# A change to a kernel

A Trainium2 kernel in raw Bass. Each change is traced through the code before it is run; then its result is given, and at the end why.

## The inputs

From the reference program:

~~~python
D_MODEL = 1024
BATCH = 1
SEQ = 128
DEPTH = 1
DEC_BATCH = 1
DEC_SEQ = 512
PAST_LEN = 128
GRID_W = 64
N_HEADS_M = 8
HEAD_DIM_M = 128
D_MLSTM = N_HEADS_M * HEAD_DIM_M
CHUNK = 64
POOL_WINDOWS = (2, 4, 8, 16)
N_POOL_GROUPS = 4
POOL_GROUP_DIM = 128
D_POOL = N_POOL_GROUPS * POOL_GROUP_DIM
N_EXPERT_GROUPS = 4
EXPERTS_PER_GROUP = 4
N_EXPERTS = N_EXPERT_GROUPS * EXPERTS_PER_GROUP
D_EXPERT = 512
TOP_K_IN_GROUP = 2
IN_SPLITS = (D_MLSTM, D_MLSTM, D_MLSTM, D_MLSTM, 4 * N_HEADS_M, D_POOL, D_MODEL, D_MODEL)
D_IN = 4 * D_MLSTM + 4 * N_HEADS_M + D_POOL + 2 * D_MODEL
GATE_OFFSET = 4 * D_MLSTM
EPS = 1e-6
NEG = -1e30
kernel_name = "hybrid_mlstm_pool_hiermoe_diffusion_step"
~~~

The reference program's inputs, by name, type and shape:

~~~text
x_prompt: float32 [1, 128, 1024]
x_sample: float32 [1, 512, 1024]
state_C: float32 [1, 1, 2, 8, 128, 128]
state_n: float32 [1, 1, 2, 8, 128]
state_m: float32 [1, 1, 2, 8]
c: float32 [1, 1024]
c_ctx: float32 [1024]
w_mod: float32 [1, 1024, 6144]
b_mod: float32 [1, 6144]
g_norm1: float32 [1, 1024]
w_in: float32 [1, 1024, 6688]
b_in: float32 [1, 6688]
gn_gain: float32 [1, 1024]
w_pool_grp: float32 [1, 4, 128, 128]
pool_scale: float32 [1, 512]
w_proj_a: float32 [1, 1024, 1024]
w_proj_b: float32 [1, 512, 1024]
w_out: float32 [1, 1024, 1024]
g_norm2: float32 [1, 1024]
w_router_grp: float32 [1, 1024, 4]
b_router_grp: float32 [1, 4]
w_router_exp: float32 [1, 1024, 4, 4]
b_router_exp: float32 [1, 4, 4]
w_exp_gate: float32 [1, 16, 1024, 512]
w_exp_up: float32 [1, 16, 1024, 512]
w_exp_down: float32 [1, 16, 512, 1024]
g_final: float32 [1024]
~~~

## The kernel

This version passes the check below. Parts that the changes do not touch are left out, as marked.

~~~python
import concourse.bass as bass
from concourse import mybir
from contextlib import ExitStack
import numpy as np
F32 = mybir.dt.float32
F32R = mybir.dt.float32r
I32 = mybir.dt.int32
ALU = mybir.AluOpType
ACT = mybir.ActivationFunctionType
AX = mybir.AxisListType.X
P = 128
D = 1024
KT = D // P
TC, TL = 128, 512
T = TC + TL
NT = T // P
NL = TL // P
HALF = T // 2
H = 8
# ... lines 20 to 27 left out
CH = 2048
NRAW = 4
EG, EE = 4, 4
NE = EG * EE
DE = 512
FT = DE // P
SLOTS = 128
# ... lines 35 to 37 left out
ERAW, ESPL = 4, 3
# ... lines 39 to 44 left out
N_O, N_G, N_B, N_A, N_OUT = 4, 8, 2, 4, 4
# ... lines 46 to 50 left out
AT_O = AT_MOD2 + N_MOD2
AT_G = AT_O + N_O
AT_B = AT_G + N_G
AT_A = AT_B + N_B
AT_OUT = AT_A + N_A
C_ID, C_ONE, C_FWD, C_BWD, C_STRICT, C_IOTA, C_NEGF, C_NEGB = (P * i for i in range(8))
# ... lines 57 to 61 left out
C_END = C_EPS + 1
# ... lines 63 to 65 left out
        self.eng, self.sem, self.base, self.n = eng, sem, 0, 0
    def on(self, ins):
        ins.then_inc(self.sem, 1)
        self.n += 1
    def wait(self):
        self.eng.wait_ge(self.sem, self.base + self.n)
    def do(self, ins):
        self.on(ins)
        self.wait()
    def enter(self, base):
        self.base, self.n = base, 0
def layer_kernel(nc, x_d, c_d, wst_d, wg_d, bg_d, col_d, wpool_d, wr_d, br_d, st_d, m0_d, cst_d,
                 rcnt_d, wexp_d, y_d, so_d, mo_d):
    ctx = ExitStack()
    with ctx:
        base = -(-nc.sbuf_base // 32) * 32
        ctx.enter_context(nc.sbuf_tensor("arena", [P, 207 * 256], F32))
        def at(name, kib, shape, dt=F32):
            return nc.alloc_sbuf_tensor_at(name, shape, dt, offset=base + int(kib * 1024))
        def sem(name):
            return ctx.enter_context(nc.semaphore(name))
        cst = at("cst", 0, [P, C_END])
        ident, ones = cst[:, C_ID:C_ID + P], cst[:, C_ONE:C_ONE + P]
        iota = cst[:, C_IOTA:C_IOTA + P]
        eps = cst[:, C_EPS:C_EPS + 1]
        col = at("col", 4.25, [P, W_END])
        mod = at("mod", 4.875, [P, 48, 2])
        gain = at("gain", 5.25, [P, KT, 2])
# ... lines 94 to 108 left out
        wr = at("wr", 7.25, [P, KT, EG + NE])
        br = at("br", 7.875, [P, EG + NE])
        raw = [at(f"raw{s}", 8 + 8 * s, [P, CH]) for s in range(NRAW)]
        whi = [at(f"whi{s}", 40 + 16 * s, [P, CH], F32R) for s in range(2)]
        wlo = [at(f"wlo{s}", 48 + 16 * s, [P, CH], F32R) for s in range(2)]
        hhi = at("hhi", 72, [P, KT, T], F32R)
        hlo = at("hlo", 92, [P, KT, T], F32R)
        hn = at("hn", 112, [P, KT, T])
# ... lines 117 to 121 left out
        TMP = 182.75
# ... lines 123 to 134 left out
        S = at("S", 51, [P, 20 * P])
# ... lines 136 to 146 left out
        TH = at("TH", 132, [P, 2 * KT, T])
# ... lines 148 to 154 left out
        mgh = at("mgh", 112, [P, KT, T], F32R)
        mgl = at("mgl", TMP, [P, KT, T], F32R)
        xres = at("xres", 132, [P, KT, T])
# ... lines 158 to 164 stand in the diff
        selT = at("selT", 61, [P, 2, T], F32R)
        th = at("th", 66, [P, DE])
        act_ = at("act", 68, [P, DE])
        aTh = at("aTh", 70, [P, FT, SLOTS], F32R)
# ... lines 169 to 173 left out
        tkh = at("tkh", 152, [P, NT, D], F32R)
        tkl = at("tkl", 172, [P, NT, D], F32R)
        wtok = at("wtok", 195, [P, NT, NE])
        rank = at("rank", 195.5, [P, NT, NE + 2])
        RT = 196
        lg = at("lg", RT, [P, NT, EG + NE])
        r5 = at("r5", RT + 0.5, [P, 12, NT])
        goh = at("goh", RT + 1, [P, NT, EG])
        les = at("les", RT + 1.125, [P, NT, EE])
        o1 = at("o1", RT + 1.25, [P, NT, EE])
        o2 = at("o2", RT + 1.375, [P, NT, EE])
# ... lines 185 to 192 stand in the diff
            return ps[:, 2 * (e % 4):2 * (e % 4) + 2, 0:HALF]
        def halves(ap):
            return ap.rearrange("p (a n) -> p a n", a=2)
        def f32(t):
            return t.bitcast(F32)
        d_const, d_x, d_st, d_pool, d_wp, d_xr = (sem(n) for n in (
            "d_const", "d_x", "d_st", "d_pool", "d_wp", "d_xr"))
        raw_full = [sem(f"raw_full{s}") for s in range(NRAW)]
        raw_free = [sem(f"raw_free{s}") for s in range(NRAW)]
        hi_ready = sem("hi_ready")
        blk_ready, blk_free = sem("blk_ready"), sem("blk_free")
        s_csil, s_sq, s_ssq, s_rstd, s_hn, s_hhi, s_hlo = (sem(n) for n in (
            "s_csil", "s_sq", "s_ssq", "s_rstd", "s_hn", "s_hhi", "s_hlo"))
        s_wgh, s_wgl, s_gps, s_gate, s_lsg, s_grow, s_gtok = (sem(n) for n in (
            "s_wgh", "s_wgl", "s_gps", "s_gate", "s_lsg", "s_grow", "s_gtok"))
        s_init, s_mrow, s_modT = sem("s_init"), sem("s_mrow"), sem("s_modT")
        s_pick, s_qst, s_kst, s_m, s_kw, s_sc, s_sev, s_tdg, s_exp, s_p, s_pv, s_nm = (
            sem(n) for n in ("s_pick", "s_qst", "s_kst", "s_m", "s_kw", "s_sc", "s_sev", "s_tdg",
                             "s_exp", "s_p", "s_pv", "s_nm"))
        m_free, qc5_free, qc1_free, pv6_free, pv7_free = (sem(n) for n in (
            "m_free", "qc5_free", "qc1_free", "pv6_free", "pv7_free"))
        s_o, s_hd, s_yh, s_yl = (sem(n) for n in ("s_o", "s_hd", "s_yh", "s_yl"))
        s_pool, s_ybh, s_mg, s_mgh, s_mgl, s_xr = (sem(n) for n in (
            "s_pool", "s_ybh", "s_mg", "s_mgh", "s_mgl", "s_xr"))
        s_sq2, s_ssq2, s_rs2, s_h2, s_lg, s_ex, s_am, s_rk, s_tkp, s_tk, s_tkl, s_cnt = (sem(n) for n in (
            "s_sq2", "s_ssq2", "s_rs2", "s_h2", "s_lg", "s_ex", "s_am", "s_rk", "s_tkp", "s_tk",
            "s_tkl", "s_cnt"))
        e_full = [sem(f"e_full{s}") for s in range(ERAW)]
        e_free = [sem(f"e_free{s}") for s in range(ERAW)]
        e_hi, e_mm = sem("e_hi"), sem("e_mm")
        e_th, e_act, e_sel, e_selp, e_selT, e_cmb, e_add, e_gat, e_aTp = (sem(n) for n in (
            "e_th", "e_act", "e_sel", "e_selp", "e_selT", "e_cmb", "e_add", "e_gat", "e_aTp"))
# ... lines 225 to 230 stand in the diff
        v_head, v_item, a_head = sem("dve_head_steps"), sem("dve_item_steps"), sem("act_loop_steps")
        block = ctx.enter_context(nc.Block())
        E_V, E_G8, E_U, E_O, E_Y, E_TH, E_PL, E_B, E_A, E_OUT, E_END = (
            16, 32, 33, 37, 45, 53, 69, 73, 81, 89, 97)
        CV, CU, CO, CTH, CB, CA, COUT = 8, 12, 14, 18, 26, 28, 32
# ... lines 236 to 239 left out
        def _(sp):
# ... lines 241 to 246 left out
            for s in range(NRAW):
                sp.sem_inc(raw_free[s], 1)
            for s in range(ERAW):
                sp.sem_inc(e_free[s], 1)
# ... lines 251 to 254 left out
            sp.wait_ge(blk_ready, E_OUT)
            for s in range(ERAW):
                if s == ERAW - 1:
                    sp.wait_ge(blk_ready, E_END)
                sp.dma_start(eraw[s][:, :], wexp_d[0, s, :, :]).then_inc(e_full[s], 16)
# ... lines 260 to 273 left out
        @block.gpsimd
        def _(gp):
# ... lines 276 to 281 stand in the diff
            def pick_rows(h):
                for d in range(2):
                    row = cst[0:R16, bass.ds(h + (C_ID + d * H), 1)]
                    gp.tensor_tensor(pick[d][:, :], ones[0:R16, :], row.broadcast_to([R16, P]),
# ... lines 286 to 290 left out
            gp.wait_ge(pv7_free, 1 + 3 * H)
# ... lines 292 to 295 left out
            gp.wait_ge(s_nm, H)
            gp.wait_ge(d_pool, 16)
            for g, w in enumerate(WIN):
# ... lines 299 to 339 left out
                st.do(gp.tensor_tensor(CP[1 - src][:, 0:TC], cs, rcnt[:, g, 0:TC], ALU.mult))
                st.do(gp.tensor_tensor(U[:, g, 0:TC], CP[1 - src][:, 0:TC], U[:, g, 0:TC],
                                       ALU.subtract))
            gp.dma_start(wpool[:, :, :], wpool_d).then_inc(d_wp, 16)
# ... lines 344 to 354 stand in the diff
            act.sem_inc(blk_free, 4)
            st = Steps(act, a_steps)
            def split_hi(slot, use, p):
                act.wait_ge(raw_full[slot], (use + 1) * 16)
                act.activation(whi[p][:, :], raw[slot][:, :], ACT.Copy).then_inc(hi_ready, 1)
            def inv_rms(out, in_, n, sem_):
                st.do(act.activation(out, in_, ACT.Ln, bias=eps, scale=1.0 / n))
                act.activation(out, out, ACT.Exp, scale=-0.5).then_inc(sem_, 1)
            act.wait_ge(d_const, 16 * N_SMALL)
            act.activation(csil[:, :, 2:4], cin[:, :, :], ACT.Tanh, scale=0.5).then_inc(s_csil, 1)
            act.activation(wgh[:, :, :], wgr[:, :, :], ACT.Copy).then_inc(s_wgh, 1)
            act.wait_ge(d_x, 16)
            for k in range(KT):
                act.activation(hn[:, k, :], xT[:, k, :], ACT.Square).then_inc(s_sq, 1)
            act.wait_ge(s_ssq, 1)
# ... lines 370 to 380 left out
            act.activation(halves(gI[:, :]), ps[0:R16, 6:8, 0:HALF], ACT.Identity,
                           bias=bg[0:R16, :]).then_inc(s_gate, 1)
            act.activation(halves(gF[:, :]), ps[32:32 + R16, 6:8, 0:HALF], ACT.Identity,
                           bias=bg[32:32 + R16, :]).then_inc(s_gate, 1)
# ... lines 385 to 388 left out
            with act.Fori(0, N_QK // NRAW) as i:
                for j in range(NRAW):
                    split_hi((j + 1) % NRAW, i + AT_QK // NRAW + (j + 1) // NRAW, (j + 1) % 2)
                    for b in range(2):
                        e = 2 * j + b
                        act.wait_ge(blk_ready, i * 8 + e + 1)
                        act.activation(halves(QK[:, i * 8 + e, :]), pair(e), ACT.Identity,
                                       bias=col[:, bass.ds(i * 8 + e + B_IN, 1)])\
# ... lines 397 to 404 left out
            for v in range(H):
# ... lines 406 to 409 left out
                act.activation(halves(vst[v % 2][:, :]), pair(e), ACT.Identity,
                               bias=col[:, 16 + v:17 + v]).then_inc(blk_free, 1)
# ... lines 412 to 427 left out
            for j in range(N_U):
# ... lines 429 to 431 left out
                for b in range(2):
                    e = E_U + 2 * j + b
                    act.wait_ge(blk_ready, e + 1)
                    act.activation(halves(U[:, 2 * j + b, :]), pair(e), ACT.Identity,
                                   bias=col[:, 24 + 2 * j + b:25 + 2 * j + b]).then_inc(blk_free, 1)
            act.wait_ge(s_gtok, 1)
            def scores_weights(i, hp, last=False):
                h, dg, off = i * 2 + hp, DG[hp], OFF[hp]
                def off_exp(d, j, o, t0, n):
                    act.activation(off[d][:, o:o + n], ps[:, 2 + d, t0:t0 + n], ACT.Exp,
                                   bias=a_tok[:, j + 1, bass.ds(h + d * H, 1)])
# ... lines 443 to 460 left out
                for d in range(2):
                    act.activation(kw[hp][d][:, :], ps[:, 4, 2 * P:3 * P], ACT.Copy,
                                   scale=ws_tok[:, bass.ds(h + d * H, 1)]).then_inc(s_kw, 1)
# ... lines 464 to 466 left out
                if not last:
                    act.activation(kst[:, :], QK[:, h + (H + 1), :], ACT.Copy).then_inc(s_kst, 1)
            def final_state(i, hp):
                h = i * 2 + hp
                act.wait_ge(s_pv, h * 6 + 6)
                act.activation(stC[:, :, h, :], ps[:, 7, 0:2 * V1].rearrange(
                    "p (d n) -> p d n", n=V1), ACT.Copy).then_inc(pv7_free, 1)
            def mod_row(i, hp):
                c1 = AT_MOD2 + 2 * hp + 1
                act.wait_ge(raw_free[c1 % NRAW], i + c1 // NRAW + 2)
                act.activation(mrow[:, :], ps[0:4, 0, 0:2 * P], ACT.Copy).then_inc(s_mrow, 1)
            act.activation(kst[:, :], QK[:, H, :], ACT.Copy).then_inc(s_kst, 1)
# ... lines 479 to 486 left out
                mod_row(i + 1, 0)
            i = H // 2 - 1
# ... lines 489 to 497 stand in the diff
                for b in range(2):
                    e, f = E_O + 2 * j + b, 2 * j + b
                    act.wait_ge(blk_ready, e + 1)
                    act.activation(halves(O[:, f, :]), pair(e), ACT.Tanh, scale=0.5,
                                   bias=col[:, 28 + f:29 + f]).then_inc(blk_free, 1)
# ... lines 503 to 506 left out
            with act.Fori(0, N_G // NRAW) as i:
                for j in range(NRAW):
                    c = AT_G + j + 1
                    split_hi(c % NRAW, i + c // NRAW, (j + 1) % 2)
                    for b in range(2):
                        f = 2 * j + b
                        act.wait_ge(blk_ready, i * 8 + E_TH + f + 1)
                        act.activation(halves(TH[:, i * 8 + f, :]), pair(E_TH + f), ACT.Tanh,
                                       scale=0.5, bias=col[:, bass.ds(i * 8 + 36 + f, 1)])\
                           .then_inc(blk_free, 1)
            for g in range(NG):
                act.wait_ge(blk_ready, E_PL + g + 1)
                act.activation(halves(ybh[:, g, :]), pair(E_PL + g), ACT.Copy,
                               scale=col[:, P_S + g:P_S + g + 1]).then_inc(s_ybh, 1)
            split_hi((AT_B + 1) % NRAW, (AT_B + 1) // NRAW, 1)
            for k in range(KT):
                act.activation(hhi[:, k, :], Y[:, k, :], ACT.Copy, scale=half_gn[:, k:k + 1])\
                   .then_inc(s_yh, 1)
# ... lines 525 to 538 stand in the diff
            def expert_hi(c, n=0, used=True):
                act.wait_ge(e_full[c % ERAW], (n * (ECH // ERAW) + c // ERAW + 1) * 16)
                if used:
# ... lines 542 to 561 stand in the diff
                               ps[:, 4 + 2 * a:6 + 2 * a, :], ACT.Copy).then_inc(e_xgh, 1)
            def tanh_gate(x, n):
                act.wait_ge(e_mm, n * ECH + 4 * x + 4)
                act.activation(th[:, :], ps[:, 0, :], ACT.Tanh, scale=0.5).then_inc(e_th, 1)
            def act_hi(x, n):
                act.wait_ge(e_aTp, n * 2 + x + 1)
                act.activation(aTh[:, :, :].rearrange("p f n -> p (f n)"), ps[:, 0, :],
                               ACT.Copy).then_inc(e_aTh, 1)
            def out_hi(x, n):
# ... lines 571 to 573 left out
                act.activation(yh[:, x, :].rearrange("p (a n) -> p a n", a=2), ps[:, 2:4, :],
                               ACT.Copy, scale=wslot[:, x:x + 1]).then_inc(e_yh, 1)
# ... lines 576 to 613 left out
        def _(dve):
            st = Steps(dve, v_steps)
            def split_lo(slot, p, ci):
                dve.wait_ge(hi_ready, ci + 1)
                dve.tensor_tensor(wlo[p][:, :], raw[slot][:, :], f32(whi[p][:, :]), ALU.subtract)\
                   .then_inc(raw_free[slot], 1)
            def by(ap, shape):
                return ap.broadcast_to(shape)
# ... lines 622 to 648 left out
            def modulate(dst, src, k, shift):
                return [dve.tensor_scalar(dst[:, k, a:b], src[:, k, a:b], gain[:, k, c:c + 1],
                                          mod[:, shift + k, c:c + 1], ALU.mult, ALU.add)
                        for c, a, b in ((0, 0, TC), (1, TC, T))]
# ... lines 653 to 720 left out
            def products(i, hp):
                h, dg, off = i * 2 + hp, DG[hp], OFF[hp]
                dve.wait_ge(s_sev, h * 5 + 5)
                for d in range(2):
# ... lines 725 to 728 left out
                    ins = dve.tensor_tensor(diag, diag, S[:, :].rearrange(
# ... lines 730 to 733 left out
                    for j in (range(0, 3), range(1, 4))[d]:
                        o = (OFF_F, OFF_B)[d][j - d]
                        t0, n = ((j + 1) * P, (3 - j) * P) if d == 0 else (0, j * P)
                        ins = dve.tensor_tensor(off[d][:, o:o + n], off[d][:, o:o + n],
# ... lines 738 to 760 left out
            def outputs(i, hp, last=False):
# ... lines 762 to 778 left out
                if not last:
                    dve.tensor_copy(qst[:, :], QK[:, h + 1, TC:T]).then_inc(s_qst, 1)
                assert hs.n == HEAD_STEPS, hs.n
            dve.tensor_copy(qst[:, :], QK[:, 0, TC:T]).then_inc(s_qst, 1)
# ... lines 783 to 791 left out
            i = H // 2 - 1
            exponents(i, 1)
            numerators(i, 0)
            products(i, 1)
# ... lines 796 to 804 stand in the diff
            for t in range(NT):
                hv = Vt[:, t, :, 0:DH]
                st.do(dve.tensor_tensor(tmp, hv, hv, ALU.mult))
                ins = dve.tensor_reduce(hss[:, t, :], tmp, AX, ALU.add)
                if t < NT - 1:
                    st.do(ins)
                else:
                    ins.then_inc(s_hd, 1)
# ... lines 813 to 820 left out
            for k in range(KT):
                e = E_Y + k
                dve.wait_ge(blk_free, 4 + E_Y)
                dve.wait_ge(blk_ready, e + 1)
# ... lines 825 to 832 left out
            for g in range(NG):
                dve.wait_ge(s_ybh, g + 1)
                dve.scalar_tensor_tensor(halves(ybl[:, g, :]), pair(E_PL + g),
                                         col[:, P_S + g:P_S + g + 1], halves(f32(ybh[:, g, :])),
                                         ALU.mult, ALU.subtract).then_inc(blk_free, 1)
            split_lo((AT_B + 1) % NRAW, 1, CB + 1)
            for k in range(KT):
                dve.wait_ge(s_yh, k + 1)
                dve.scalar_tensor_tensor(hlo[:, k, :], Y[:, k, :], half_gn[:, k:k + 1],
                                         f32(hhi[:, k, :]), ALU.mult, ALU.subtract).then_inc(s_yl, 1)
                e = E_B + k
                dve.wait_ge(blk_ready, e + 1)
# ... lines 845 to 851 left out
            for k in range(KT):
                e = E_A + k
                dve.wait_ge(blk_free, 4 + E_B + k + 1)
                dve.wait_ge(blk_ready, e + 1)
                dve.scalar_tensor_tensor(halves(TH[:, KT + k, :]), halves(TH[:, KT + k, :]), 1.0,
                                         pair(e), ALU.add, ALU.mult).then_inc(blk_free, 1)
                dve.wait_ge(blk_free, 4 + e + 1)
                dve.tensor_tensor(TH[:, k, :], TH[:, k, :], TH[:, KT + k, :], ALU.add)\
# ... lines 860 to 870 stand in the diff
                e = E_OUT + k
                dve.wait_ge(blk_ready, e + 1)
                pa, pb = ps[:, 2 * (e % 4), :], ps[:, 2 * (e % 4) + 1, :]
                for j, (c, src, a, b) in enumerate(((0, pa[:, 0:TC], 0, TC),
# ... lines 875 to 879 left out
                dve.sem_inc(blk_free, 1)
                dve.sem_inc(s_xr, 1)
                if k in (0, 2):
                    ci = COUT + 2 + k // 2
                    split_lo((AT_OUT + 2 + k // 2) % NRAW, ci % 2, ci)
            def expert_lo(c, n=0):
                dve.wait_ge(e_hi, n * ECH + c + 1)
                dve.tensor_tensor(elo[c % ESPL][:, :], eraw[c % ERAW][:, :],
                                  f32(ehi[c % ESPL][:, :]), ALU.subtract)\
                   .then_inc(e_free[c % ERAW], 1)
# ... lines 890 to 903 stand in the diff
            def first_max(out, vals, mx):
                st.do(dve.tensor_tensor(t5[:, :, :], vals, over(mx, 4), ALU.is_equal))
                wt = cst[:, C_WT:C_WT + 4 * NT].rearrange("p (t n) -> p t n", n=4)
# ... lines 907 to 914 stand in the diff
            dve.tensor_tensor(t4[:, :, :], gl, over(gm, EG), ALU.subtract).then_inc(s_ex, 1)
            first_max(goh[:, :, :], gl, gm)
            le = lg[:, :, EG:].rearrange("p t (g e) -> p t g e", g=EG)
            st.do(dve.tensor_tensor(t16[:, :, :, :], le, by(goh[:, :, :].unsqueeze(3),
# ... lines 919 to 925 left out
            st.do(dve.tensor_reduce(v2, les[:, :, :], AX, ALU.max))
            dve.tensor_tensor(ed, v2, v1, ALU.subtract).then_inc(s_ex, 1)
            first_max(o2[:, :, :], les[:, :, :], v2)
# ... lines 929 to 938 stand in the diff
            st.do(dve.tensor_scalar(wa, wa, 0.5, None, ALU.mult))
            st.do(dve.tensor_tensor(wb, wa, ed, ALU.mult))
            st.on(dve.tensor_tensor(o1[:, :, :], o1[:, :, :], over(wa, EE), ALU.mult))
            st.do(dve.tensor_tensor(o2[:, :, :], o2[:, :, :], over(wb, EE), ALU.mult))
            st.do(dve.tensor_tensor(o1[:, :, :], o1[:, :, :], o2[:, :, :], ALU.add))
# ... lines 944 to 972 stand in the diff
                          for x in (xgh, xgl))
                dve.tensor_tensor(lo, ps[:, 4 + 2 * a:6 + 2 * a, :], f32(hi), ALU.subtract)\
                   .then_inc(e_xgl, 1)
# ... lines 976 to 991 left out
            def act_lo(x, n):
                dve.wait_ge(e_aTh, n * 2 + x + 1)
                dve.tensor_tensor(aTl[:, :, :].rearrange("p f n -> p (f n)"), ps[:, 0, :],
                                  f32(aTh[:, :, :]).rearrange("p f n -> p (f n)"),
                                  ALU.subtract).then_inc(e_aTl, 1)
            def out_lo(x, n):
                dve.wait_ge(e_yh, n * 2 + 3 + x)
                dve.scalar_tensor_tensor(yl[:, x, :].rearrange("p (a n) -> p a n", a=2),
# ... lines 1000 to 1006 stand in the diff
            rounds = dve.value_load(rounds_i[0:1, 0:1], min_val=1, max_val=ROUNDS)
            with dve.Fori(0, rounds) as r:
# ... lines 1009 to 1042 left out
            for k in range(KT):
                dve.scalar_tensor_tensor(yout[:, k, :], xres[:, k, :], col[:, G_F + k:G_F + k + 1],
                                         rs2[:, :], ALU.mult, ALU.mult).then_inc(s_yo, 1)
        @block.tensor
        def _(pe):
            def mm(out, lhsT, rhs, start, stop):
                return nc.tensor.matmul(out, lhsT, rhs, start=start, stop=stop)
            def three(groups, lh, ll, rh, rl, start, stop):
                for l, r, a, b in ((lh, rh, start, False), (lh, rl, False, False),
                                   (ll, rh, False, stop)):
                    for out, cut in groups:
                        last = mm(out, l, cut(r), a, b)
# ... lines 1055 to 1074 stand in the diff
                    last = mm(out, csil[:, k, 2 - 2 * c2:6 - 2 * c2],
# ... lines 1076 to 1081 stand in the diff
                q = c // 2
# ... lines 1083 to 1094 stand in the diff
                                           ident[0:4, 0:4])
            last.then_inc(s_modT, 1)
            pe.wait_ge(s_wgl, 1)
# ... lines 1098 to 1107 left out
            def v_rows(v, e):
# ... lines 1109 to 1114 left out
                last.then_inc(blk_ready, 1)
# ... lines 1116 to 1164 left out
            def values(i, hp, last=False):
# ... lines 1166 to 1184 left out
                for b in range(2):
                    ins = mm(ps[:, 5, 4 * b:4 * b + 4], mrow[:, b * P:(b + 1) * P], ident[0:4, 0:4],
# ... lines 1187 to 1205 left out
                for d in range(2):
                    ins = mm(ps[:, 7, d * V1:(d + 1) * V1], kw[hp][d][:, :], Vt[:, 0, h, :],
# ... lines 1208 to 1233 left out
            for k in range(H):
# ... lines 1235 to 1241 left out
                last.then_inc(blk_ready, 1)
# ... lines 1243 to 1247 left out
            for g in range(NG):
# ... lines 1249 to 1253 left out
                last.then_inc(blk_ready, 1)
            pe.wait_ge(blk_free, 4 + E_B)
            for j in range(N_B):
                dense(AT_B + j, j % 2, E_B + 4 * j, rh=ybh, rl=ybl, kt=NG)
# ... lines 1258 to 1279 stand in the diff
                for k in range(KT):
# ... lines 1281 to 1297 stand in the diff
                    for t in range(NT):
                        for src in (tkh, tkl):
                            last = mm(out, src[:, t, k * P:(k + 1) * P], sel[:, t, :],
# ... lines 1301 to 1318 left out
            def chunk(c, n):
                pe.wait_ge(e_free[c % ERAW], n * (ECH // ERAW) + c // ERAW + 2)
# ... lines 1321 to 1326 stand in the diff
                        last = three([(ps[:, c // 2, :], lambda w, k=k: w[:, k * DE:(k + 1) * DE])],
                                     xgh[:, kk, x * SLOTS:(x + 1) * SLOTS],
                                     xgl[:, kk, x * SLOTS:(x + 1) * SLOTS], hi, lo,
# ... lines 1330 to 1348 left out
            pe.wait_ge(s_tkl, NT)
            pe.wait_ge(e_sel, 1)
            gather()
            pe.wait_ge(s_cnt, 1)
            rounds = pe.value_load(rounds_i[0:1, 0:1], min_val=1, max_val=ROUNDS)
# ... lines 1354 to 1360 stand in the diff
                        combine(n * KT, k)
                    inner_T(0, n)
# ... lines 1363 to 1378 left out
                    pe.wait_ge(e_sel, n + 2)
# ... lines 1380 to 1383 left out
                    down(1, n)
            pe.wait_ge(e_xgl, rounds * (NPAIR * 2) + 2)
# ... lines 1386 to 1397 stand in the diff
    c[:, C_ID:C_ID + P] = r == q
    c[:, C_ONE:C_ONE + P] = 1
    c[:, C_STRICT:C_STRICT + P] = r < q
# ... lines 1401 to 1416 left out
def _layout(i):
# ... lines 1418 to 1441 left out
    wr = np.concatenate([i["w_router_grp"][0], i["w_router_exp"][0].reshape(D, NE)], 1)
    br = np.concatenate([i["b_router_grp"][0], i["b_router_exp"][0].reshape(NE)])
    st = np.concatenate([i["state_C"][0, 0], i["state_n"][0, 0][..., None]], -1)
# ... lines 1445 to 1450 left out
    cst, rcnt = _constants()
# ... lines 1452 to 1468 left out
    for name, shape in _OUTS:
# ... lines 1470 to 1478 left out
~~~

## The check

Each version is built for the chip and then run in the instruction-level simulator with its race detector on. The run must end, and the outputs must be finite and agree with the reference within bounds. A version can fail by a data race, a semaphore race, a deadlock, NaN or inf, wrong values, a read of memory that it has not written, or a refusal by the build. The simulator fills memory that was never written with NaN and refuses most reads of bytes that still belong to an earlier tile.

## Change 1, to the kernel above

~~~diff
--- before.py
+++ after.py
@@ -158,7 +158,7 @@
         n2 = at("n2", 152, [P, KT, T])
         h2 = at("h2", 112, [P, KT, T])
         rs2 = at("rs2", 192.5, [P, T])
-        eraw = [at(f"eraw{s}", o, [P, CH]) for s, o in enumerate((72, 80, 88, 199))]
+        eraw = [at(f"eraw{s}", o, [P, CH]) for s, o in enumerate((72, 80, 88, 199.25))]
         ehi = [at(f"ehi{s}", 8 + 16 * s, [P, CH], F32R) for s in range(ESPL)]
         elo = [at(f"elo{s}", 16 + 16 * s, [P, CH], F32R) for s in range(ESPL)]
         sel = at("sel", 56, [P, NT, 2 * SLOTS], F32R)
@@ -185,8 +185,10 @@
         t4 = at("t4", RT + 1.5, [P, NT, EE])
         t5 = at("t5", RT + 1.625, [P, NT, EE])
         t16 = at("t16", RT + 1.75, [P, NT, EG, EE])
-        am = at("am", RT + 2.25, [P, NT, NE])
-        thr = at("thr", RT + 2.75, [P, 8])
+        am = at("am", RT + 2.25, [P, NT + 1, NE])
+        thr = at("thr", RT + 2.625, [P, 8])
+        cum = at("cum", RT + 2.65625, [P, NT + 1, NE])
+        lgT = at("lgT", 128.5, [EG + NE, T])
         yout = at("yout", 152, [P, KT, T])
         ps = ctx.enter_context(nc.psum_tensor("ps", [P, 8, 512], F32))
         def pair(e):
@@ -225,6 +227,8 @@
         e_xgh, e_xgl, e_aTh, e_aTl, e_yh, e_yl = (sem(n) for n in (
             "e_xgh", "e_xgl", "e_aTh", "e_aTl", "e_yh", "e_yl"))
         s_round = sem("s_round")
+        s_hn2, s_sum, s_lgp, s_lgT, s_sumf, s_sum1 = (sem(n) for n in (
+            "s_hn2", "s_sum", "s_lgp", "s_lgT", "s_sumf", "s_sum1"))
         s_sqf, s_ssf, s_rsf, s_out = sem("s_sqf"), sem("s_ssf"), sem("s_rsf"), sem("s_out")
         s_yo, s_sto = sem("s_yo"), sem("s_sto")
         a_steps, v_steps, g_steps = sem("act_steps"), sem("dve_steps"), sem("pool_steps")
@@ -276,6 +280,15 @@
             st = Steps(gp, g_steps)
             gp.memset(gOne[:, :], 1.0).then_inc(s_init, 1)
             gp.memset(Vt[:, :, :, DH:V1], 1.0).then_inc(s_init, 1)
+            def sum_squares(sq, done):
+                gp.wait_ge(done[0], 1)
+                for k in range(1, KT):
+                    gp.wait_ge(done[0], k + 1)
+                    if k > 1:
+                        gp.wait_ge(done[1], k - 1)
+                    gp.tensor_tensor(sq[:, 0, :], sq[:, 0, :], sq[:, k, :], ALU.add)\
+                      .then_inc(done[1], 1)
+            sum_squares(hn, (s_sq, s_sum1))
             gp.wait_ge(s_gtok, 1)
             gp.dma_start(stC[:, :, :, :], st_d).then_inc(d_st, 16)
             gp.wait_ge(blk_ready, E_O)
@@ -344,11 +357,13 @@
             gp.sem_inc(s_pool, 1)
             gp.wait_ge(s_mgl, KT)
             gp.dma_start(xres[:, :, :], x_d).then_inc(d_xr, 16)
+            sum_squares(n2, (s_sq2, s_sum))
             gp.wait_ge(s_rs2, 1)
             for x in range(2):
                 gp.memset(f32(yh[:, x, :]), 0.0).then_inc(e_yh, 1)
                 gp.memset(f32(yl[:, x, :]), 0.0).then_inc(e_yl, 1)
             gp.memset(f32(selT[:, :, :]), 0.0).then_inc(e_selT, 1)
+            sum_squares(h2, (s_sqf, s_sumf))
         @block.scalar
         def _(act):
             act.dma_start(xT[:, :, :], x_d).then_inc(d_x, 16)
@@ -489,9 +504,10 @@
             scores_weights(i, 1, last=True)
             final_state(i, 0)
             mod_row(i, 1)
+            act.wait_ge(s_p, H)
+            split_hi(AT_O % NRAW, AT_O // NRAW, 0)
             final_state(i, 1)
             act.wait_ge(s_nm, H)
-            split_hi(AT_O % NRAW, AT_O // NRAW, 0)
             for j in range(N_O):
                 c = AT_O + j + 1
                 split_hi(c % NRAW, c // NRAW, (j + 1) % 2)
@@ -525,14 +541,18 @@
             done = [E_B + 4, E_B + 8] + [E_A + 2 * j + 2 for j in range(6)]
             for j in range(N_A + N_OUT):
                 c = AT_A + j
-                act.wait_ge(blk_ready, done[j])
-                split_hi(c % NRAW, c // NRAW, j % 2)
-                if 2 <= j < 2 + N_A:
-                    if j == 2:
-                        act.wait_ge(s_yl, KT)
-                    for k in (2 * j - 4, 2 * j - 3):
-                        act.wait_ge(s_mg, k + 1)
-                        act.activation(mgh[:, k, :], TH[:, k, :], ACT.Copy).then_inc(s_mgh, 1)
+                if j == 2:
+                    act.wait_ge(s_yl, KT)
+                ks = range(max(2 * j - 4, 0), 2 * j - 2) if j < 2 + N_A else ()
+                if j < 1 + N_A:
+                    act.wait_ge(blk_ready, done[j])
+                    split_hi(c % NRAW, c // NRAW, j % 2)
+                for k in ks:
+                    act.wait_ge(s_mg, k + 1)
+                    act.activation(mgh[:, k, :], TH[:, k, :], ACT.Copy).then_inc(s_mgh, 1)
+                if j >= 1 + N_A:
+                    act.wait_ge(blk_ready, done[j])
+                    split_hi(c % NRAW, c // NRAW, j % 2)
             for k in range(KT):
                 act.wait_ge(s_xr, k + 1)
                 act.activation(n2[:, k, :], xres[:, k, :], ACT.Square).then_inc(s_sq2, 1)
@@ -542,20 +562,32 @@
                     act.wait_ge(e_mm, n * ECH + c - ESPL + 1)
                 act.activation(ehi[c % ESPL][:, :], eraw[c % ERAW][:, :], ACT.Copy)\
                    .then_inc(e_hi, 1)
-            act.wait_ge(blk_ready, E_END)
-            for c in range(ESPL):
-                expert_hi(c, used=False)
             act.wait_ge(s_ssq2, 1)
             inv_rms(halves(rs2[:, :]), ps[:, 0:2, 0:HALF], D, s_rs2)
+            for k in range(KT):
+                act.wait_ge(s_hn2, k + 1)
+                for c, a, b in ((0, 0, TC), (1, TC, T)):
+                    ins = act.activation(h2[:, k, a:b], h2[:, k, a:b], ACT.Identity,
+                                         bias=mod[:, 24 + k, c:c + 1], scale=gain[:, k, c:c + 1])
+                ins.then_inc(s_h2, 1)
+            act.wait_ge(s_lgp, 1)
+            act.activation(halves(lgT[:, :]), ps[0:EG + NE, 2:4, 0:HALF], ACT.Copy)\
+               .then_inc(s_lgT, 1)
+            def token_hi(t):
+                act.wait_ge(s_tkp, t + 1)
+                act.activation(tkh[:, t, :].rearrange("p (a n) -> p a n", a=2),
+                               ps[:, 4 + 2 * (t % 2):6 + 2 * (t % 2), :], ACT.Copy)\
+                   .then_inc(s_tk, 1)
+            for t in range(2):
+                token_hi(t)
             act.wait_ge(s_ex, 1)
             act.activation(t4[:, :, :], t4[:, :, :], ACT.Exp).then_inc(s_lg, 1)
             act.wait_ge(s_ex, 2)
             act.activation(r5[:, 4, :], r5[:, 4, :], ACT.Exp).then_inc(s_lg, 1)
-            for t in range(NT):
-                act.wait_ge(s_tkp, t + 1)
-                act.activation(tkh[:, t, :].rearrange("p (a n) -> p a n", a=2),
-                               ps[:, 4 + 2 * (t % 2):6 + 2 * (t % 2), :], ACT.Copy)\
-                   .then_inc(s_tk, 1)
+            for t in range(2, NT):
+                token_hi(t)
+            for c in range(ESPL):
+                expert_hi(c, used=False)
             def tokens_hi(a, count):
                 act.wait_ge(e_gat, count)
                 act.activation(xgh[:, 4 * a:4 * a + 4, :].rearrange("p (b k) n -> p b (k n)", b=2),
@@ -796,9 +828,9 @@
             outputs(i, 0)
             dve.wait_ge(s_nm, H - 1)
             numerators(i, 1)
+            split_lo(AT_O % NRAW, 0, CO)
             outputs(i, 1, last=True)
             dve.wait_ge(s_nm, H)
-            split_lo(AT_O % NRAW, 0, CO)
             split_lo((AT_O + 1) % NRAW, 1, CO + 1)
             tmp = Y[:, 0:2, :].rearrange("p a n -> p (a n)")[:, 0:H * DH].rearrange(
                 "p (h n) -> p h n", n=DH)
@@ -860,11 +892,14 @@
                    .then_inc(s_mg, 1)
                 if k % 2 == 1:
                     ci = CA + 2 + k // 2
-                    split_lo((AT_A + 2 + k // 2) % NRAW, ci % 2, ci)
+                    if k < KT - 1:
+                        split_lo((AT_A + 2 + k // 2) % NRAW, ci % 2, ci)
                     for kk in (k - 1, k):
                         dve.wait_ge(s_mgh, kk + 1)
                         dve.tensor_tensor(mgl[:, kk, :], TH[:, kk, :], f32(mgh[:, kk, :]),
                                           ALU.subtract).then_inc(s_mgl, 1)
+                    if k == KT - 1:
+                        split_lo((AT_A + 2 + k // 2) % NRAW, ci % 2, ci)
             dve.wait_ge(d_xr, 16)
             st.wait()
             for k in range(KT):
@@ -890,14 +925,24 @@
             st.do(dve.scalar_tensor_tensor(gain[:, :, :], mod[:, 32:40, :], 1.0,
                                            by(col[:, G_2:G_2 + KT].unsqueeze(2), [P, KT, 2]),
                                            ALU.add, ALU.mult))
-            for c in range(ESPL):
-                expert_lo(c)
+            st.on(dve.memset(am[:, NT, :], 0.0))
+            st.on(dve.memset(cum[:, 0, :], 0.0))
             dve.wait_ge(s_rs2, 1)
             for k in range(KT):
-                st.do(dve.tensor_tensor(h2[:, k, :], xres[:, k, :], rs2[:, :], ALU.mult))
-                ctx_part, lat_part = modulate(h2, h2, k, 24)
-                st.on(ctx_part)
-                lat_part.then_inc(s_h2, 1)
+                dve.tensor_tensor(h2[:, k, :], xres[:, k, :], rs2[:, :], ALU.mult).then_inc(s_hn2, 1)
+            def token_lo(t):
+                dve.wait_ge(s_tk, t + 1)
+                dve.tensor_tensor(tkl[:, t, :].rearrange("p (a n) -> p a n", a=2),
+                                  ps[:, 4 + 2 * (t % 2):6 + 2 * (t % 2), :],
+                                  f32(tkh[:, t, :]).rearrange("p (a n) -> p a n", a=2),
+                                  ALU.subtract).then_inc(s_tkl, 1)
+            def choose(q):
+                at_ = slice(0, 2) if q is None else bass.ds(q * 2 + 2, 2)
+                shape = [P, NT, 2, SLOTS]
+                dve.tensor_tensor(sel[:, :, :].rearrange("p t (x n) -> p t x n", x=2),
+                                  by(iota.unsqueeze(1).unsqueeze(1), shape),
+                                  by(rank[:, :, at_].unsqueeze(3), shape), ALU.is_equal)\
+                   .then_inc(e_sel, 1)
             gm, se, v1, v2, ed, pw, wa, wb = (r5[:, i, :] for i in range(8))
             def over(ap, n):
                 return by(ap.unsqueeze(2), [P, NT, n])
@@ -907,8 +952,10 @@
                 st.do(dve.tensor_tensor(t5[:, :, :], t5[:, :, :], wt, ALU.mult))
                 st.do(dve.tensor_reduce(r5[:, 8, :], t5[:, :, :], AX, ALU.max))
                 st.do(dve.tensor_tensor(out, t5[:, :, :], over(r5[:, 8, :], 4), ALU.is_equal))
+            for t in range(2):
+                token_lo(t)
             dve.wait_ge(s_rk, 1)
-            st.do(dve.tensor_tensor(lg[:, :, :], ps[:, 2, 0:NT * (EG + NE)].rearrange(
+            st.do(dve.tensor_tensor(lg[:, :, :], ps[:, 0, 0:NT * (EG + NE)].rearrange(
                 "p (t n) -> p t n", t=NT), by(br[:, :].unsqueeze(1), [P, NT, EG + NE]), ALU.add))
             gl = lg[:, :, 0:EG]
             st.do(dve.tensor_reduce(gm, gl, AX, ALU.max))
@@ -929,10 +976,14 @@
             st.on(dve.tensor_tensor(t5[:, :, :], o1[:, :, :], o2[:, :, :], ALU.add))
             dve.wait_ge(s_lg, 2)
             st.wait()
-            am4 = am[:, :, :].rearrange("p t (g e) -> p t g e", g=EG)
+            am4 = am[:, 0:NT, :].rearrange("p t (g e) -> p t g e", g=EG)
             gb = by(goh[:, :, :].unsqueeze(3), [P, NT, EG, EE])
             dve.tensor_tensor(am4, by(t5[:, :, :].unsqueeze(2), [P, NT, EG, EE]), gb, ALU.mult)\
                .then_inc(s_am, 1)
+            dve.wait_ge(s_am, 1)
+            for t in range(NT):
+                st.do(dve.tensor_tensor(cum[:, t + 1, :], cum[:, t, :], am[:, t, :], ALU.add))
+            dve.sem_inc(s_am, 1)
             st.do(dve.tensor_reduce(se, t4[:, :, :], AX, ALU.add))
             st.do(dve.scalar_tensor_tensor(pw, ed, 1.0, se, ALU.add, ALU.mult))
             st.do(dve.reciprocal(wa, pw))
@@ -944,29 +995,22 @@
             st.do(dve.tensor_tensor(wtok[:, :, :].rearrange("p t (g e) -> p t g e", g=EG),
                                     by(o1[:, :, :].unsqueeze(2), [P, NT, EG, EE]), gb, ALU.mult))
             dve.wait_ge(s_rk, 2)
-            rk = ps[:, 3, 0:NT * NE].rearrange("p (t n) -> p t n", t=NT)
-            st.do(dve.scalar_tensor_tensor(rank[:, :, 0:NE], rk, 1.0, am[:, :, :], ALU.add, ALU.mult))
+            rk = ps[:, 1, 0:NT * NE].rearrange("p (t n) -> p t n", t=NT)
+            st.do(dve.scalar_tensor_tensor(rank[:, :, 0:NE], rk, 1.0, am[:, 0:NT, :], ALU.add,
+                                            ALU.mult))
             st.do(dve.tensor_scalar(rank[:, :, 0:NE], rank[:, :, 0:NE], -1.0, None, ALU.add))
             st.do(dve.tensor_scalar(rank[:, :, NE:NE + 2], rank[:, :, 0:2], -float(SLOTS), None,
                                     ALU.add))
-            st.do(dve.tensor_reduce(thr[:, 5:6], ps[:, 3, NT * NE:NT * NE + NE], AX, ALU.max))
+            st.do(dve.tensor_reduce(thr[:, 5:6], ps[:, 1, NT * NE:NT * NE + NE], AX, ALU.max))
             st.do(dve.tensor_scalar(thr[:, 0:5], cst[:, C_THR:C_THR + ROUNDS], thr[:, 5:6], None,
                                     ALU.is_lt))
             st.do(dve.tensor_reduce(thr[:, 6:7], thr[:, 0:5], AX, ALU.add))
             dve.tensor_copy(rounds_i[0:1, 0:1], thr[0:1, 6:7]).then_inc(s_cnt, 1)
-            for t in range(NT):
-                dve.wait_ge(s_tk, t + 1)
-                dve.tensor_tensor(tkl[:, t, :].rearrange("p (a n) -> p a n", a=2),
-                                  ps[:, 4 + 2 * (t % 2):6 + 2 * (t % 2), :],
-                                  f32(tkh[:, t, :]).rearrange("p (a n) -> p a n", a=2),
-                                  ALU.subtract).then_inc(s_tkl, 1)
-            def choose(q):
-                at_ = slice(0, 2) if q is None else bass.ds(q * 2 + 2, 2)
-                shape = [P, NT, 2, SLOTS]
-                dve.tensor_tensor(sel[:, :, :].rearrange("p t (x n) -> p t x n", x=2),
-                                  by(iota.unsqueeze(1).unsqueeze(1), shape),
-                                  by(rank[:, :, at_].unsqueeze(3), shape), ALU.is_equal)\
-                   .then_inc(e_sel, 1)
+            choose(None)
+            for t in range(2, NT):
+                token_lo(t)
+            for c in range(ESPL):
+                expert_lo(c)
             def tokens_lo(a, count):
                 dve.wait_ge(e_xgh, count)
                 hi, lo = (x[:, 4 * a:4 * a + 4, :].rearrange("p (b k) n -> p b (k n)", b=2)
@@ -1000,7 +1044,6 @@
                                          ps[:, 2:4, :], wslot[:, x:x + 1],
                                          f32(yh[:, x, :]).rearrange("p (a n) -> p a n", a=2),
                                          ALU.mult, ALU.subtract).then_inc(e_yl, 1)
-            choose(None)
             for a in range(2):
                 tokens_lo(a, a + 1)
             dve.wait_ge(s_cnt, 1)
@@ -1055,20 +1098,23 @@
                 return last
             def cut_half(a):
                 return lambda r: r[:, a * HALF:(a + 1) * HALF]
-            def block_out(e, wh, wl, kt, at_w, rh, rl):
+            def block_out(e, wh, wl, kt, at_w, rh, rl, ready=None):
                 groups = [(pair(e)[:, a, :], cut_half(a)) for a in range(2)]
                 for k in range(kt):
+                    if ready is not None:
+                        pe.wait_ge(ready, k + 1)
                     o = at_w + k * P
                     last = three(groups, wh[:, o:o + P], wl[:, o:o + P], rh[:, k, :], rl[:, k, :],
                                  k == 0, k == kt - 1)
                 return last
             def chunk_split(slot, use):
                 pe.wait_ge(raw_free[slot], use + 2)
-            def dense(c, p, e0, i=0, rh=hhi, rl=hlo, kt=KT, per_i=0, between=None):
+            def dense(c, p, e0, i=0, rh=hhi, rl=hlo, kt=KT, per_i=0, ready=None):
                 chunk_split(c % NRAW, i + c // NRAW)
                 for b in range(CH // (kt * P)):
                     pe.wait_ge(blk_free, i * per_i + e0 + b + 1)
-                    block_out(e0 + b, whi[p], wlo[p], kt, b * kt * P, rh, rl).then_inc(blk_ready, 1)
+                    block_out(e0 + b, whi[p], wlo[p], kt, b * kt * P, rh, rl,
+                              ready if b == 0 else None).then_inc(blk_ready, 1)
             def mod_chunk(slot, use, out, c2):
                 pe.wait_ge(raw_full[slot], (use + 1) * 16)
                 for k in range(KT):
@@ -1076,6 +1122,11 @@
                               raw[slot][:, k * 2 * P:(k + 1) * 2 * P],
                               k == 0 and c2 == 0, k == KT - 1 and c2 == 1)
                 last.then_inc(raw_free[slot], 1)
+            def square_sums(sq, summed, done):
+                pe.wait_ge(summed, KT - 1)
+                for a in range(2):
+                    last = mm(ps[:, a, 0:HALF], ones, sq[:, 0, a * HALF:(a + 1) * HALF], True, True)
+                last.then_inc(done, 1)
             pe.wait_ge(d_const, 16 * N_SMALL)
             pe.wait_ge(s_csil, 4)
             for c in range(N_MOD1):
@@ -1083,12 +1134,7 @@
                 mod_chunk(c % NRAW, c // NRAW, ps[0:4, 2 + q // 2, (q % 2) * 2 * P:
                                                   (q % 2 + 1) * 2 * P], c % 2)
                 if c == N_MOD1 // 2 - 1:
-                    for k in range(KT):
-                        pe.wait_ge(s_sq, k + 1)
-                        for a in range(2):
-                            last = mm(ps[:, a, 0:HALF], ones, hn[:, k, a * HALF:(a + 1) * HALF],
-                                      k == 0, k == KT - 1)
-                    last.then_inc(s_ssq, 1)
+                    square_sums(hn, s_sum1, s_ssq)
             for b in range(8):
                 pe.wait_ge(s_mrow, b // 4 + 1)
                 last = nc.tensor.transpose(ps[:, 4, 4 * b:4 * b + 4], mrow1[:, b * P:(b + 1) * P],
@@ -1258,22 +1304,17 @@
             pe.wait_ge(s_yl, KT)
             for j in range(N_A):
                 dense(AT_A + j, j % 2, E_A + 2 * j)
-            pe.wait_ge(s_mgl, KT)
             for j in range(N_OUT):
-                dense(AT_OUT + j, j % 2, E_OUT + 2 * j, rh=mgh, rl=mgl)
+                dense(AT_OUT + j, j % 2, E_OUT + 2 * j, rh=mgh, rl=mgl,
+                      ready=s_mgl if j == 0 else None)
             pe.wait_ge(blk_free, 4 + E_END)
-            for k in range(KT):
-                pe.wait_ge(s_sq2, k + 1)
+            square_sums(n2, s_sum, s_ssq2)
+            for k in range(KT):
+                pe.wait_ge(s_h2, k + 1)
                 for a in range(2):
-                    last = mm(ps[:, a, 0:HALF], ones, n2[:, k, a * HALF:(a + 1) * HALF],
-                              k == 0, k == KT - 1)
-            last.then_inc(s_ssq2, 1)
-            pe.wait_ge(s_h2, KT)
-            for t in range(NT):
-                for k in range(KT):
-                    last = mm(ps[:, 2, t * (EG + NE):(t + 1) * (EG + NE)],
-                              h2[:, k, t * P:(t + 1) * P], wr[:, k, :], k == 0, k == KT - 1)
-            last.then_inc(s_rk, 1)
+                    last = mm(ps[0:EG + NE, 2 + a, 0:HALF], wr[:, k, :],
+                              h2[:, k, a * HALF:(a + 1) * HALF], k == 0, k == KT - 1)
+            last.then_inc(s_lgp, 1)
             def token_major(t):
                 if t >= 2:
                     pe.wait_ge(s_tkl, t - 1)
@@ -1281,17 +1322,20 @@
                     last = nc.tensor.transpose(ps[:, 4 + 2 * (t % 2) + k // 4, (k % 4) * P:
                                                   (k % 4 + 1) * P], h2[:, k, t * P:(t + 1) * P], ident)
                 last.then_inc(s_tkp, 1)
-            for t in range(2):
+            token_major(0)
+            pe.wait_ge(s_rs2, 1)
+            pe.wait_ge(s_lgT, 1)
+            n = EG + NE
+            for t in range(NT):
+                last = nc.tensor.transpose(ps[:, 0, t * n:(t + 1) * n], lgT[:, t * P:(t + 1) * P],
+                                           ident[0:n, 0:n])
+            last.then_inc(s_rk, 1)
+            for t in range(1, NT):
                 token_major(t)
-            pe.wait_ge(s_am, 1)
-            for t in range(NT + 1):
-                out = ps[:, 3, t * NE:(t + 1) * NE]
-                for u in range(min(t + 1, NT)):
-                    last = mm(out, ones if u < t else cst[:, C_STRICT:C_STRICT + P], am[:, u, :],
-                              u == 0, u == min(t, NT - 1))
-            last.then_inc(s_rk, 1)
-            for t in range(2, NT):
-                token_major(t)
+            pe.wait_ge(s_am, 2)
+            out = ps[:, 1, 0:(NT + 1) * NE].rearrange("p (t n) -> p t n", n=NE)
+            mm(out, cst[:, C_STRICT:C_STRICT + P], am[:, :, :], True, False)
+            mm(out, ones, cum[:, :, :], False, True).then_inc(s_rk, 1)
             def gather():
                 for k in range(KT):
                     out = ps[:, 4 + k // 2, (k % 2) * 2 * SLOTS:(k % 2 + 1) * 2 * SLOTS]
@@ -1321,6 +1365,8 @@
                 return ehi[c % ESPL], elo[c % ESPL]
             def gate_up(x, n):
                 for c in range(4):
+                    if x == 0 and c < 2:
+                        pe.wait_ge(e_xgl, n * 2 + c + 1)
                     hi, lo = chunk(4 * x + c, n)
                     for k in range(4):
                         kk = (c % 2) * 4 + k
@@ -1354,7 +1400,6 @@
             with pe.Fori(0, rounds) as r:
                 with pe.Fori(0, NPAIR) as q:
                     n = r * NPAIR + q
-                    pe.wait_ge(e_xgl, n * 2 + 2)
                     gate_up(0, n)
                     outputs_split(n)
                     for k in range(4):
@@ -1386,12 +1431,7 @@
             outputs_split(rounds * NPAIR)
             for k in range(KT):
                 combine(rounds * (NPAIR * KT), k)
-            for k in range(KT):
-                pe.wait_ge(s_sqf, k + 1)
-                for a in range(2):
-                    last = mm(ps[:, a, 0:HALF], ones, h2[:, k, a * HALF:(a + 1) * HALF],
-                              k == 0, k == KT - 1)
-            last.then_inc(s_ssf, 1)
+            square_sums(h2, s_sumf, s_ssf)
 def _constants():
     c = np.zeros((P, C_END), np.float32)
     r, q = np.arange(P)[:, None], np.arange(P)[None, :]
~~~

### Trace

1. The hunks in order.
 - Layout: `eraw3` moves from 199 to 199.25. `am` gets six rows. `thr` moves. New `cum` at RT+2.65625 and `lgT` at 128.5, shape [20, 640].
 - Semaphores: `s_hn2, s_sum, s_lgp, s_lgT, s_sumf, s_sum1`.
 - Pool: `sum_squares` over `hn`, `n2`, `h2`, folding eight rows into row 0.
 - ACT: AT_O split moved earlier behind `s_p`. The mgh/split order changes. The h2 affine moves to ACT. `lgT` is evacuated from banks 2 and 3. `token_hi(0..1)` comes early. Expert splits come later.
 - DVE: AT_O split earlier, last mgl before its split, `s_hn2` product, `cum` prefix, logits read from bank 0, ranks from bank 1, `choose(None)` and `token_lo` reordered.
 - PE: `ready` waits in `block_out`, `square_sums`, router matmul with `wr` stationary into banks 2 and 3, transposes of `lgT` into bank 0, two rank matmuls into bank 1, per-chunk `e_xgl` waits.

2. RT area. RT = 196. `am` starts at 198.25 and takes 6·16·4 = 384 bytes, ending at 198.625. `thr` takes 32 bytes, ending at 198.65625. `cum` takes 384 bytes, ending at 199.03125. `eraw3` starts at 199.25, so the printed buffers do not touch.

3. Top of SBUF. `eraw3` ends at 199.25 + 8 = 207.25 KiB, which is 212224 bytes above `base`; `arena` ends at 211968. The Trainium skill gives about 208 KiB usable, 212992 bytes, so 768 bytes remain for `base`. The value of `nc.sbuf_base` is not printed, and no overflow follows from the lines shown.

4. Is `lgT` in free memory? `h2 = at("h2", 112, [P, KT, T])` takes 8·640·4 = 20480 bytes, so it spans 112 to 132 KiB. Row k starts at 112 + 2.5k: row 6 is 127 to 129.5 and row 7 is 129.5 to 132. `lgT` takes 640·4 = 2.5 KiB from 128.5 to 131 on partitions 0 to 19. It therefore covers h2 row 6 columns 384 to 639 and row 7 columns 0 to 383 on those partitions. Whether h2 is still live then is decided next.

5. Life of h2. PE finishes the router matmuls with `last.then_inc(s_lgp, 1)`. ACT does `act.wait_ge(s_lgp, 1)` and then writes `lgT` with `.then_inc(s_lgT, 1)`. PE goes straight on to `token_major(0)`, whose only wait is for t >= 2, and reads `h2[:, k, 0:P]` for k = 0..7. For k = 7 that is 129.5 to 130 KiB on all 128 partitions, inside `lgT`.
 The `s_lgp` increment precedes these eight transposes. PE waits on `s_lgT` only after `token_major(0)`, and ACT waits on `s_tkp` only in `token_hi`, after the `lgT` write. Nothing orders the ACT write of `lgT` against the PE read of h2 row 7. This is a data race across two engines.

6. Later reads of h2. `pe.wait_ge(s_lgT, 1)` comes before the `lgT` transposes and `token_major(1..4)`. Token 1 reads row 7 columns 128 to 255, token 2 reads row 7 columns 256 to 383, and tokens 3 and 4 read row 6 columns 384 to 639. All of these hold logits on partitions 0 to 19. The values going into `tkh`/`tkl` are wrong on any schedule: features 768..787 or 896..915 of those tokens become router logits. That would be finite wrong values even without the race.

7. First Pool sum. `gp.wait_ge(done[0], k + 1)` for k = 1 needs two squares. From k = 2 the wait on `done[1]` is k-1, and k = 7 waits for 6 and makes the seventh increment. PE waits for `KT - 1` = 7. The printed read of hn row 0 by PE is ordered, and `s_ssq` follows it.

8. Second sum. `n2` squares come from ACT with `s_sq2`, and Pool starts after its own xres DMA issue. `s_xr` orders the squares after the xres update. PE then writes banks 0 and 1 after `blk_free` reaches 4 + E_END. No cycle appears: ACT needs `s_ssq2`, PE needs `s_sum`, and Pool needs only `s_sq2` and its own earlier `s_sum` increments.

9. mgh/mgl. For j = 5 ACT makes mgh 6 and 7 before its wait on `blk_ready`. DVE at k = 7 takes mgl 6 and 7 before `split_lo`. PE block E_OUT waits `s_mgl` up to 8 through `ready`. Its weights for j = 0 come from the split at j = 4, which is before both. The chain runs forward without a deadlock.

10. AT_O split. `act.wait_ge(s_p, H)` precedes whi[0] at 40..48, and DVE writes wlo[0] at 48..56 over part of `S` (51..61) after `numerators(i, 1)`. The last printed reads of `S` are in `products(i, 1)`, earlier on DVE. The other buffers in that area and the bodies of `outputs` and `numerators` are left out, so no finding is made there.

11. h2 affine on ACT. DVE writes row k and increments `s_hn2`; ACT rewrites both column ranges in place, and only the second increments `s_h2`. ScalarE is strict FIFO. The increment sits on the later instruction of the same queue, and PE waits k+1 for row k. No other writer is active on h2 up to this point.

12. PSUM. The logits go to `ps[0:20, 2:4]`, in banks freed by the E_END wait. Bank 0 is written by the `lgT` transposes after `s_rs2`, so ACT has finished reading banks 0 and 1. Bank 1 takes one start matmul of 6·16 = 96 columns and one accumulate over the same columns, then `s_rk` = 2. DVE's bank 0 read finishes before it produces `s_am`, and in any case is another bank.

13. Ranks. `am[:, NT]` and `cum[:, 0]` are zeroed through `st.on` and awaited by later `st` waits. `cum[t+1] = cum[t] + am[t]`, so column group t is strict·am[t] + ones·cum[t], and t = 5 gives the total. `dve.sem_inc(s_am, 1)` comes after the last `st.do` wait, so PE at `s_am` 2 sees everything. The arithmetic matches the removed loop.

14. Gate waits. Chunk 0 waits `e_xgl` n·2+1 and chunk 1 waits n·2+2. Chunks 2 and 3 use the same kk ranges as 0 and 1, so all of `xgl` is covered.

15. Weighing. The overlap of `lgT` with live h2 rows is certain from the addresses. It gives both an unordered ACT write against the PE reads in `token_major(0)` and corrupted tokens afterwards. The race is reached first, at `lgT` evacuation, long before outputs are compared, and the detector needs only the missing order. The forecast is a data race report on h2/`lgT`, with wrong values as the fallback should the detector miss it.

Verdict before the run: it fails with a data race (chance of passing: 4 in 100).

### Result

The version failed with a data race.

~~~text
RaceCondition: Single-core race (core 0)
WRITE(lgT_174) without proper synchronization with prior op READ(h2_136) which is PE instruction #4155, but this WRITE is only synchronized with PE instructions through #4147.
Prior Instruction I-6666 :  PE Matmult out=[dt.float32@ps_set+2944:[[4096, 128], [1, 128]]] in=[dt.float32@cst_49_set:[[1052, 128], [1, 128]], dt.float32@h2_136_set+4480:[[5120, 128], [1, 128]]] start_tensor_calc=True stop_tensor_calc=True is_transpose=True tile_size=(128, 128) tile_position=(0, 0)  update:S[s_tkp]++1
Current Instruction I-1457 : ACT Activation wait:S[s_lgp]>=1 out=[dt.float32@lgT_174_set:[[640, 20], [1, 640]]] in=[dt.float32@ps_set+1024:[[4096, 20], [512, 2], [1, 320]], 0, 1, 0] func=ActivationFunctionType.Copy  update:S[s_lgT]++1
~~~

## Trying a fix

Step 5 holds: `lgT_174` is I-1457, waiting only on `s_lgp`; `h2_136+4480` is row 7 in I-6666, PE #4155, beyond #4147. `lgT` needs dead bytes. Separately, `token_major(4)` awaits `s_tkl` 3, but `token_lo(2)` follows `s_rk` 2, signalled later by PE: a deadlock.

~~~diff
--- before.py
+++ after.py
@@ -189,5 +189,5 @@
         thr = at("thr", RT + 2.625, [P, 8])
         cum = at("cum", RT + 2.65625, [P, NT + 1, NE])
-        lgT = at("lgT", 128.5, [EG + NE, T])
+        lgT = at("lgT", 8, [EG + NE, T])
         yout = at("yout", 152, [P, KT, T])
         ps = ctx.enter_context(nc.psum_tensor("ps", [P, 8, 512], F32))
@@ -1331,5 +1331,5 @@
                                            ident[0:n, 0:n])
             last.then_inc(s_rk, 1)
-            for t in range(1, NT):
+            for t in range(1, NT - 1):
                 token_major(t)
             pe.wait_ge(s_am, 2)
@@ -1337,4 +1337,5 @@
             mm(out, cst[:, C_STRICT:C_STRICT + P], am[:, :, :], True, False)
             mm(out, ones, cum[:, :, :], False, True).then_inc(s_rk, 1)
+            token_major(NT - 1)
             def gather():
                 for k in range(KT):
~~~

At 8 to 10.5 KiB `lgT` lies in dead `raw0` and in `ehi[0]`, whose first write follows `s_tkp` 5, after the `lgT` transposes. The kernel before the change already overwrote these bytes after `E_END`. Token 4 now follows the rank matmuls, so `s_rk` 2 can arrive before `token_lo(2)`. The early `AT_O` split over left-out buffers remains a risk; passing looks likely. Chance of passing: 80 in 100.

The patched version passed the check.

The pass confirms the two mends together: neither the race nor a deadlock appears, though no run tested either hunk alone, and the patched version was not run on a chip. The patch cures both faults, since `lgT` leaves `h2` and the wait cycle is broken. It gives up only the place of token 4's transposes ahead of the rank matmuls. The printed lines show no further place to mend.

## Why change 1 failed

The deciding rule comes from the code and the message: a buffer placed by address may be written only once every read of what those bytes held before is ordered ahead of that write. The old kernel had no `lgT`, so nothing overwrote `h2` while PE transposed it.

The second fault's rule: an engine may not wait for a step that another engine reaches only after the first one's later increment. The old kernel kept all of `token_lo` free of that cycle, because PE gave `s_rk` 2 after only two tokens.

A chip would be harmed too: engines order themselves only by semaphores, so the overwrite is real, and the wait cycle would hang it.

The trace in hindsight. The forecast was right, by the reported cause. Step 5 decided it, and step 4's addresses recount correctly.

Step 6 is false in "That would be finite wrong values even without the race": without the race the run hangs in the cycle over `s_tkl` and `s_rk`. Step 15 is false in "with wrong values as the fallback should the detector miss it": the fallback is that deadlock. No step traced the moved `token_lo(2)` against PE's order. The patched version has neither the overlap nor the cycle.

Step 10 leaves the bodies of `outputs` and `numerators` open as left out; step 3 leaves `nc.sbuf_base` open. The patched version's pass at the same `eraw3` address settles that the space suffices.

To carry over. When a new buffer is placed by address, compare its byte range with every buffer still read after the semaphore that releases its writer. When evacuations move behind a wait, check that the engine giving that increment does not first need one of those evacuations.
